# A change to a kernel

A Trainium2 kernel in Tile. Each change is traced through the code before it is run; then its result is given, and at the end why.

## The inputs

From the reference program:

~~~python
D_MODEL = 1024
BATCH = 1
SEQ = 256
DEPTH = 1
N_MIXERS = 2
D_RNN = 1280
LRU_BLOCKS = 16
LRU_BLOCK_W = D_RNN // LRU_BLOCKS
CONV_W = 4
LRU_C = 8.0
N_HEADS = 16
N_KV_HEADS = 4
HEAD_DIM = 64
GROUP = N_HEADS // N_KV_HEADS
WINDOW = 128
ATT_BLOCK = WINDOW
Q_DIM = N_HEADS * HEAD_DIM
KV_DIM = N_KV_HEADS * HEAD_DIM
QKV_DIM = Q_DIM + 2 * KV_DIM
N_GROUPS = 4
EXPERTS_PER_GROUP = 8
N_EXPERTS = N_GROUPS * EXPERTS_PER_GROUP
TOP_K = 2
D_EXPERT = 512
MOE_BLOCK = 128
ALPHA = (2 * DEPTH) ** 0.25
BETA = (8 * DEPTH) ** -0.25
LN_EPS = 1e-5
N_REC_LAYERS = (DEPTH + N_MIXERS - 1) // N_MIXERS
N_ATT_LAYERS = DEPTH // N_MIXERS
DEPTH_2 = 2
ALPHA_2 = (2 * DEPTH_2) ** 0.25
BETA_2 = (8 * DEPTH_2) ** -0.25
N_A = (DEPTH_2 + 1) // 2
N_B = DEPTH_2 // 2
D_FF = 2816
ML_HEADS = 4
ML_DQK = D_MODEL // (2 * ML_HEADS)
ML_DV = D_MODEL // ML_HEADS
ML_QK = ML_HEADS * ML_DQK
ML_PROJ = 2 * ML_QK + 2 * D_MODEL + 4 * ML_HEADS
CHUNK = 64
N_Q_HEADS = D_MODEL // HEAD_DIM
BLOCK = 128
def setup_inputs(seed=0):
    out = dict(first_inputs(seed))
    for name, value in second_inputs(seed + 1).items():
        if name != "x":
            out[name + "_2"] = value
    return out
def setup_inputs(seed=0):
    import zlib
    import numpy as np
    out = dict(_drawn_inputs(seed))
    spreads = {}
    factors = {'rec_conv_b': 2.821,
     'rec_b_r': 34.006,
     'rec_b_i': 26.102,
     'moe_b_group': 4.853,
     'moe_b_expert': 4.93,
     'ml_norm_g_2': 26.488,
     'at_sink_2': 31.648}
    for name, (base, spread) in spreads.items():
        noise = np.random.default_rng([zlib.crc32(name.encode()), seed]).standard_normal(out[name].shape)
        drawn = base * np.exp(spread * noise) if base else spread * noise
        out[name] = __import__('jax').numpy.asarray(drawn.astype(out[name].dtype))
    for name, factor in factors.items():
        out[name] = (out[name] * factor).astype(out[name].dtype)
    return out
~~~

## The kernel

This version passes the check below. Parts that the changes do not touch are left out, as marked.

~~~python
import math
from contextlib import ExitStack
import numpy as np
import concourse.bass as bass
import concourse.tile as tile
from concourse import mybir
F32 = mybir.dt.float32
F16 = mybir.dt.float16
I32 = mybir.dt.int32
AF = mybir.ActivationFunctionType
OP = mybir.AluOpType
AX = mybir.AxisListType.X
P = 128
S = 256
D = 1024
KD = D // P
NT = S // P
D_RNN = 1280
CT = D_RNN // P
BW = 80
N_EXP = 32
CAP = 32
D_EXP = 512
D_FF = 2816
NF = D_FF // P
H = 4
DV = 256
NQ = 16
HD = 64
EPS = 1e-5
ALPHA1 = 2.0 ** 0.25
ALPHA2 = 4.0 ** 0.25
WIN = 128
BIG = 1e30
SW = 256.0
SX = 16.0
SH = 4.0
SY = 4.0
CE = 2048
RAW = 2
GATE_PAIRS = [[kt for kt in range(CT)
               if any((kt * P) // BW <= n <= (kt * P + P - 1) // BW
                      for n in range((m * P) // BW, (m * P + P - 1) // BW + 1))]
              for m in range(CT)]
N_PAIRS = sum(len(x) for x in GATE_PAIRS)
GATE_M_PER_CHUNK = 5
GATE_COLS = max(sum(len(x) for x in GATE_PAIRS[m:m + GATE_M_PER_CHUNK])
                for m in range(0, CT, GATE_M_PER_CHUNK)) * P
class Stream:
    def __init__(self, nc, spool, hpool, ns, nh):
        self.nc, self.spool, self.hpool = nc, spool, hpool
        self.cap = {"s": ns, "h": nh}
        self.live = {"s": [], "h": []}
# ... lines 54 to 57 left out
        self.prep_at = 0
        self.hold = False
        self.limit = 0
        self.given = {}
        self.halves = None
    def add(self, ap, cols, kind, pool="s"):
        self.chunks.append((ap, cols, kind, pool))
        return len(self.chunks) - 1
    def _slot(self, pool, c, dtype):
        live = self.live[pool]
        while live and live[0][1]:
            live.pop(0)
        if len(live) >= self.cap[pool]:
            return None
        live.append([c, False])
        if pool == "s":
            return self.spool.tile([P, CE], F32, tag="w", name=f"ws{c}")
        if dtype == F32:
            return self.hpool.tile([P, CE], F32, tag="wp", name=f"wm{c}")
        return self.hpool.tile([P, 2, CE], F16, tag="wp", name=f"wp{c}")
    def _free(self, pool, c):
        for e in self.live[pool]:
            if e[0] == c:
                e[1] = True
    def loads(self):
        while self.dma_at < len(self.chunks):
            c = self.dma_at
            ap, cols, kind, pool = self.chunks[c]
            if pool == "h" and any(x[2] != "raw" for x in self.chunks[self.prep_at:c]):
                return
            t = self.given.get(pool) if pool not in self.cap else self._slot(pool, c, F32)
            if t is None:
                return
            self.stage[c] = t
            if c == self.halves:
                self.nc.sync.dma_start(t[:, :cols // 2], ap[:, :cols // 2])
                self.nc.sync.dma_start(t[:, cols // 2:cols], ap[:, cols // 2:])
            else:
                self.nc.sync.dma_start(t[:, :cols], ap)
            self.dma_at += 1
    def give(self, name, ap):
        self.given[name] = ap
        self.loads()
    def prep_one(self):
        c = self.prep_at
        if c >= len(self.chunks):
            return False
        ap, cols, kind, pool = self.chunks[c]
        if kind == "raw":
            self.prep_at += 1
            return True
        if c not in self.stage:
            self.loads()
            if c not in self.stage:
                return False
        t = self._slot("h", c, F16)
        if t is None:
            return False
        w = self.stage.pop(c)
        scale = kind
# ... lines 118 to 126 left out
    def pump(self, n=1):
        self.loads()
        if not self.hold:
            for _ in range(n):
                if self.prep_at >= self.limit or not self.prep_one():
                    break
        self.loads()
    def get(self, c):
        while self.prep_at <= c:
            if not self.prep_one():
                raise RuntimeError(f"chunk {c} cannot be had")
        self.loads()
        if self.chunks[c][2] == "raw":
            return self.stage[c]
        return self.pair[c]
    def done(self, c):
        if self.chunks[c][2] == "raw":
            self.stage.pop(c, None)
            if self.chunks[c][3] in self.cap:
                self._free(self.chunks[c][3], c)
        else:
            self.pair.pop(c, None)
            self._free("h", c)
class Build:
    def __init__(self, tc, ins, out, ns=7, nh=7, stages=None):
        self.tc, self.nc, self.i, self.out = tc, tc.nc, ins, out
        self.ns, self.nh = ns, nh
        self.stages = stages
    def mm3(self, ps, w, x, first, last, swap=False):
        mm = self.nc.tensor.matmul
        wh, wl = w
        xh, xl = x
        a = ((wh, xh), (wl, xh), (wh, xl))
        for n, (l, r) in enumerate(a):
            mm(ps, l, r, start=first and n == 0, stop=last and n == 2)
    def run(self):
        with ExitStack() as ctx:
            tc, nc = self.tc, self.nc
            ctx.enter_context(tc.manual_schedule())
            self.cp = ctx.enter_context(tc.tile_pool(name="cp", bufs=1))
            self.act = ctx.enter_context(tc.tile_pool(name="act", bufs=1))
            sp = ctx.enter_context(tc.tile_pool(name="sp", bufs=self.ns))
            hp = ctx.enter_context(tc.tile_pool(name="hp", bufs=self.nh))
            self.pj = ctx.enter_context(tc.tile_pool(name="pj", bufs=4, space=bass.MemoryType.PSUM))
            self.po = ctx.enter_context(tc.tile_pool(name="po", bufs=1, space=bass.MemoryType.PSUM))
# ... lines 172 to 175 left out
    def bank(self, name):
        return self.pj.tile([P, 512], F32, tag="pj", name=name)
    def plan(self):
        st, i = self.st, self.i
        self.c = {}
        def seq(key, ap, kind):
            self.c[key] = [st.add(ap[n], ap.shape[-1], kind) for n in range(ap.shape[0])]
# ... lines 183 to 199 left out
        st.halves = self.c["moe"][N_EXP // 4 - 1, "w2", 1, 3]
# ... lines 201 to 215 left out
    def const_tile(self, shape, dtype, name):
        return self.cp.tile(shape, dtype, name=name)
    def consts(self):
# ... lines 219 to 236 left out
        self.xa = self.act.tile([P, NT, D], F32, name="xa")
        nc.scalar.dma_start(self.xa, i["x_tok"])
        self.xhl = self.act.tile([P, CE], F32, name="xhl")
        xhl = self.xhl.bitcast(F16).rearrange("p (a k s) -> p a k s", a=2, k=KD)
        self.xh, self.xl = xhl[:, 0], xhl[:, 1]
        self.rr = self.act.tile([P, NT, D], F32, name="rr")
    def ln_rows(self, n):
        t = self.act.tile([P, 2, D], F32, tag="lnr", name=f"lnr{n}")
        self.nc.gpsimd.dma_start(t, self.i["ln_row"][n:n + 1].to_broadcast([P, 2, D]))
        self.lnr = t
    def rstd(self, out, var, eps):
        nc = self.nc
        nc.gpsimd.tensor_scalar_add(out, var, eps)
        nc.gpsimd.tensor_tensor(out, out, self.mhalf.to_broadcast(list(out.shape)), op=OP.pow)
    def ln_a(self, n, tt, src, rc):
        nc = self.nc
        r = self.rr[:, tt]
        mv = self.ln_stats(n, tt, r, [
            lambda h=h: nc.vector.scalar_tensor_tensor(r[:, h * 512:(h + 1) * 512], self.xa[:, tt, h * 512:(h + 1) * 512],
                                                       rc, src[h], op0=OP.mult, op1=OP.add) for h in range(2)])
        return r, mv
    def ln_stats(self, n, tt, r, make):
        nc = self.nc
        stt = self.act.tile([P, 2, 6], F32, tag="bst", bufs=2, name=f"bst{n}_{tt}")
        mv = self.act.tile([P, 3], F32, tag="mv", bufs=2, name=f"mv{n}_{tt}")
        for m in make:
            m()
        for h in range(2):
            nc.vector.bn_stats(stt[:, h], r[:, h * 512:(h + 1) * 512])
        nc.vector.bn_aggr(mv[:, 0:2], stt)
        return mv
    def ln_z(self, z, r, mv, eps):
        self.rstd(mv[:, 2:3], mv[:, 1:2], eps)
        for h in range(2):
            s = slice(h * 512, (h + 1) * 512)
            self.nc.vector.tensor_scalar(z[:, s], r[:, s], mv[:, 0:1], mv[:, 2:3], op0=OP.subtract, op1=OP.mult)
        return z
    def ln_t(self, n, tt, z, split=True, defer=False):
        nc = self.nc
        tab = self.lns if split else self.lnc
        xs = self.act.tile([P, KD, P], F32, tag="xs", bufs=2, name=f"xs{n}_{tt}")
        t0 = tt * P
        ps = [self.po.tile([P, 512], F32, tag=f"po{tt}{h}", name=f"lt{n}_{tt}{h}") for h in range(2)]
        def high(h):
            ks = slice(4 * h, 4 * h + 4)
            nc.scalar.activation(self.xh[:, ks, t0:t0 + P], xs[:, ks, :], AF.Copy)
        for h in range(2):
            for k in range(4):
                kk = 4 * h + k
                nc.tensor.transpose(ps[h][:, k * P:(k + 1) * P], z[:, kk * P:(kk + 1) * P], self.ident)
        for h in range(2):
            for k in range(4):
                kk = 4 * h + k
                src, g, b = ps[h][:, k * P:(k + 1) * P], tab[:, 0, n, kk:kk + 1], tab[:, 1, n, kk:kk + 1]
                if k == 3:
                    nc.scalar.activation(xs[:, kk, :], src, AF.Identity, scale=g, bias=b)
                else:
                    nc.vector.tensor_scalar(xs[:, kk, :], src, g, b, op0=OP.mult, op1=OP.add)
            if split and not defer:
                high(h)
        def lows():
            for h in range(2):
                ks = slice(4 * h, 4 * h + 4)
                nc.vector.tensor_tensor(self.xl[:, ks, t0:t0 + P], xs[:, ks, :], self.xh[:, ks, t0:t0 + P],
                                        op=OP.subtract)
        def both():
            high(0)
            high(1)
            lows()
        if defer:
            return xs, both
        if split:
            lows()
        return xs
    def ln_x(self, tt, z):
        nc = self.nc
        nc.gpsimd.tensor_tensor(self.xa[:, tt], z, self.lnr[:, 0], op=OP.mult)
        nc.gpsimd.tensor_tensor(self.xa[:, tt], self.xa[:, tt], self.lnr[:, 1], op=OP.add)
    def ln_final(self, tt, r, mv, eps):
        nc = self.nc
        self.rstd(mv[:, 2:3], mv[:, 1:2], eps)
        sl = [slice(h * 512, h * 512 + 512) for h in range(2)]
        for s in sl:
            nc.vector.scalar_tensor_tensor(r[:, s], r[:, s], mv[:, 0:1], self.lnr[:, 0, s], op0=OP.subtract, op1=OP.mult)
        for n, s in enumerate(sl):
            nc.vector.scalar_tensor_tensor(r[:, s], r[:, s], mv[:, 2:3], self.lnr[:, 1, s], op0=OP.mult, op1=OP.add)
            (nc.sync, nc.scalar)[n].dma_start(self.out[tt * P:(tt + 1) * P, s], r[:, s])
    def x3(self, k, ts=slice(0, S)):
        return self.xh[:, k, ts], self.xl[:, k, ts]
    def wpair(self, t, a, b):
        return t[:, 0, a:b], t[:, 1, a:b]
    def out_proj(self, n, key, yh, yl, nk, scale, alpha, fill, split=True, final=False, order=None, hooks={}):
        nc, st = self.nc, self.st
        ids = self.c[key]
        lead = min(6, nk - 1)
        po = [[self.po.tile([P, 512], F32, tag=f"po{t}{h}", name=f"po{n}_{t}{h}") for h in range(2)] for t in range(2)]
        used = {}
        def step(t, k):
            c = ids[k // 2]
            w = st.get(c)
            o = (k % 2) * D
            for h in range(2):
                self.mm3(po[t][h], (yh[:, k, t * P:(t + 1) * P], yl[:, k, t * P:(t + 1) * P]),
                         self.wpair(w, o + h * 512, o + h * 512 + 512), k == 0, k == nk - 1)
            used[c] = used.get(c, 0) + 1
            if used[c] == 4:
                st.done(c)
            if t == 0 or used[c] == 4:
                st.pump(2)
        rc, eps = alpha * scale, EPS * scale * scale
# ... lines 347 to 350 left out
        for m, (t, k) in enumerate(order):
            if m in hooks:
                hooks[m]()
            if m == len(order) - 4:
                st.hold = True
            step(t, k)
        rest = [k for k in range(nk) if (1, k) not in order]
        r0, mv0 = self.ln_a(n, 0, po[0], rc)
        if final:
            self.ln_final(0, r0, mv0, eps)
            for k in rest:
                step(1, k)
            r1, mv1 = self.ln_a(n, 1, po[1], rc)
            self.ln_final(1, r1, mv1, eps)
            return
        z0 = self.ln_z(r0, r0, mv0, eps)
        for k in rest[:-2]:
            step(1, k)
        xs0 = self.ln_t(n, 0, z0, split)
        self.ln_x(0, z0)
        step(1, nk - 2)
        step(1, nk - 1)
        r1, mv1 = self.ln_a(n, 1, po[1], rc)
        z1 = self.ln_z(r1, r1, mv1, eps)
        fill(0, 0, xs0)
        st.hold = False
        st.pump(1)
        xs1 = self.ln_t(n, 1, z1, split)
# ... lines 379 to 382 left out
    def rglru(self):
        nc, st, i = self.nc, self.st, self.i
        with ExitStack() as ctx:
            wk = ctx.enter_context(self.tc.tile_pool(name="rg", bufs=2))
            xc = wk.tile([P, CT, S], F32, bufs=1, name="xc")
            aa = wk.tile([P, CT, S], F32, bufs=1, name="aa")
            vv = wk.tile([P, CT, S], F32, bufs=1, name="vv")
            mm_ = wk.tile([P, CT, S], F32, bufs=1, name="mm_")
# ... lines 391 to 401 left out
            def proj(key, m, pump=True):
                c = self.c[key][m // 2]
                w = st.get(c)
                p = self.bank(f"pr{key}{m}")
                for k in range(KD):
                    a = ((m % 2) * KD + k) * P
                    self.mm3(p[:, :S], self.wpair(w, a, a + P), xp(k), k == 0, k == KD - 1)
                if m % 2:
                    st.done(c)
                    if pump:
                        st.pump(2)
                return p
            st.get(self.c["rec_in_r"][0])
            rp = self.rp
            g = wk.tile([P, 6, CT], F32, bufs=1, name="rgp")
# ... lines 417 to 424 left out
            xrp = [wk.tile([P, S + 4], F32, bufs=1, name=f"xrp{n}") for n in range(3)]
# ... lines 426 to 429 left out
            def gate(m):
# ... lines 431 to 444 left out
                tr = wk.tile([P, S], F32, name=f"tr{m}", tag="tr")
                ti = wk.tile([P, S], F32, name=f"ti{m}", tag="ti")
# ... lines 447 to 454 left out
            def conv(m, p):
                t = xrp[m % 3]
                nc.scalar.activation(t[:, 3:3 + S], p[:, :S], AF.Copy, scale=inv)
                x = xc[:, m]
                nc.vector.tensor_scalar(x, t[:, 0:S], rp[:, cw, m:m + 1], rp[:, cb, m:m + 1], op0=OP.mult, op1=OP.add)
                for k in range(1, 4):
                    nc.vector.scalar_tensor_tensor(x, t[:, k:k + S], rp[:, cw + k, m:m + 1], x, op0=OP.mult, op1=OP.add)
# ... lines 462 to 472 left out
            def gelu(m):
                gl[m] = wk.tile([P, S], F32, name=f"gl{m}", tag="tr")
                nc.scalar.activation(gl[m], ps.pop(m)[:, :S], AF.Gelu_apprx_tanh, scale=inv)
            yb = {}
            def mix(m):
                nc.vector.tensor_tensor(vv[:, m], vv[:, m], mm_[:, m], op=OP.mult)
                nc.vector.tensor_tensor_scan(vv[:, m], aa[:, m], vv[:, m], 0.0, op0=OP.mult, op1=OP.add)
                yb[m] = wk.tile([P, S], F32, name=f"yy{m}", tag="ti")
                nc.vector.scalar_tensor_tensor(yb[m], vv[:, m], 0.5 * SY, gl[m], op0=OP.mult, op1=OP.mult)
                nc.scalar.activation(yh[:, m], yb[m], AF.Copy)
            def low(m):
                nc.vector.tensor_tensor(yl[:, m], yb[m], yh[:, m], op=OP.subtract)
# ... lines 485 to 499 left out
            self.xs = {}
            def fill(tt, part, xs):
                self.xs[tt] = xs
                if part == 1:
                    return
                for k in range(KD):
                    nc.tensor.matmul(self.logits[:, tt * 36:tt * 36 + 36], xs[:, k], self.wr[:, k], start=k == 0,
                                     stop=k == KD - 1)
            self.wr = self.act.tile([P, KD, 36], F32, name="wr")
            nc.scalar.dma_start(self.wr, i["moe_r"])
            self.out_proj(0, "rec_out", yh, yl, CT, SY * SW, ALPHA1, fill, split=False)
    def softplus(self, pool, z, shape, name):
        nc = self.nc
        t = [pool.tile(shape, F32, bufs=1, name=f"{name}{n}") for n in range(4)]
        self.log1pexp(t, z)
        nc.vector.scalar_tensor_tensor(t[3], z, 0.0, t[2], op0=OP.max, op1=OP.add)
        return t[3]
    def log1pexp(self, t, z):
        nc = self.nc
        V = nc.vector
# ... lines 520 to 529 left out
    def router_consts(self):
        nc = self.nc
        V = nc.vector
        T = lambda shape, name: self.cp.tile(shape, F32, name=name)
# ... lines 534 to 547 left out
    def router(self, wk):
        nc = self.nc
        T = lambda shape, name: wk.tile(shape, F32, bufs=1, name=name)
        V = nc.vector
        jf, jm, ones = self.jf, self.jm, self.ones
        L = T([P, NT, 36], "L")
        V.tensor_tensor(L, self.logits[:, :72].rearrange("p (t n) -> p t n", t=NT),
                        self.rb[:, None, :].to_broadcast([P, NT, 36]), op=OP.add)
        G = L[:, :, 0:4]
        def first_max(x, n, o, name):
            m, f, c = T([P, NT, 1], name + "m"), T([P, NT, 1], name + "f"), T([P, NT, n], name + "c")
            V.tensor_reduce(m, x, axis=AX, op=OP.max)
            for t in range(NT):
                V.scalar_tensor_tensor(c[:, t], x[:, t], m[:, t], jm[:, 0:n], op0=OP.is_equal, op1=OP.mult)
            V.tensor_reduce(f, c, axis=AX, op=OP.min)
            for t in range(NT):
                V.tensor_scalar(o[:, t], jm[:, 0:n], f[:, t], None, op0=OP.is_equal)
            return m
        go = T([P, NT, 4], "go")
        gm = first_max(G, 4, go, "g")
        M = T([P, 3, NT, 32], "M")
        X = T([P, NT, 32], "X")
# ... lines 570 to 587 left out
        R = p[:, 0:64].rearrange("p (t e) -> p t e", t=NT)
# ... lines 589 to 593 left out
        slot = T([P, NT, 2], "slot")
# ... lines 595 to 599 left out
        def gates():
            gg = T([P, NT, 1], "gg")
            V.tensor_reduce(gg, ge, axis=AX, op=OP.add)
            V.reciprocal(gg, gg)
            V.tensor_scalar(gt[:, :, 0:1], gt[:, :, 1:2], 1.0, None, op0=OP.add)
            V.reciprocal(gt[:, :, 0:1], gt[:, :, 0:1])
            V.tensor_tensor(gt[:, :, 0:1], gt[:, :, 0:1], gg, op=OP.mult)
            V.tensor_tensor(gt[:, :, 1:2], gt[:, :, 1:2], gt[:, :, 0:1], op=OP.mult)
        def spill():
# ... lines 609 to 618 left out
            flag = wk.tile([P, 1], I32, bufs=1, name="flag")
# ... lines 620 to 622 left out
    def moe(self, fill):
        nc, st, i = self.nc, self.st, self.i
        V = nc.vector
        with ExitStack() as ctx:
            wk = ctx.enter_context(self.tc.tile_pool(name="mo", bufs=2))
            flat = lambda t: t.rearrange("p a b -> p (a b)")
            acc = wk.tile([P, NT, D], F32, bufs=1, name="acc")
            yb = wk.tile([P, 2, D], F32, bufs=1, name="yb")
            hx = wk.tile([P, 4, D_EXP], F32, bufs=1, name="hx")
            slot, gt, gates, spill = self.router(wk)
            lnr = self.act.tile([P, 2, D], F32, tag="lnr", name="lnrw")
            for n, t in (("hx", flat(hx)), ("acc", flat(acc)), ("xhl", self.xhl), ("y", flat(yb)), ("r", flat(self.rr)),
                         ("lnr", flat(lnr))):
                st.give(n, t)
            nq = N_EXP // 4
            jq = self.jq
            sq = wk.tile([P, nq, NT, 2], F32, bufs=1, name="sq")
            for q in range(nq):
                V.tensor_scalar(sq[:, q], slot, float(-P * q), None, op0=OP.add)
            nc.scalar.dma_start(self.sk, i["at_sink"].to_broadcast([P, NQ // 2, 4]))
            def select(q):
                oh = wk.tile([P, NT, P], F32, name=f"oh{q}", tag="oh")
                og = wk.tile([P, NT, P], F32, name=f"og{q}", tag="og")
                t2 = wk.tile([P, NT, P], F32, name=f"ot{q}", tag="ot")
# ... lines 647 to 650 left out
                xg = wk.tile([P, KD, P], F32, name=f"xg{q}", tag="xg")
                for h in range(2):
                    p = self.bank(f"xg{q}_{h}")
                    for k in range(4):
                        kk = 4 * h + k
# ... lines 656 to 661 left out
                for t in range(NT):
                    V.tensor_scalar(og[:, t], og[:, t], gt[:, t, 0:1], None, op0=OP.mult)
                    V.scalar_tensor_tensor(og[:, t], t2[:, t], gt[:, t, 1:2], og[:, t], op0=OP.mult, op1=OP.add)
                p = self.bank(f"st{q}")
                for t in range(NT):
                    nc.tensor.transpose(p[:, t * P:(t + 1) * P], og[:, t], self.ident)
                sT = wk.tile([P, S], F32, name=f"sT{q}", tag="sT")
                nc.scalar.activation(sT, p[:, :S], AF.Copy)
                return xg, sT
            def quad_in(q, xg):
                hp = {}
                for m in ("w1", "w3"):
                    hp[m] = self.bank(f"h{m}{q}")
                for h in range(2):
                    for m in ("w1", "w3"):
                        ws = [st.get(self.c["moe"][q, m, h, e]) for e in range(4)]
                        for k in range(4):
                            for e in range(4):
                                r = slice(e * CAP, (e + 1) * CAP)
                                nc.tensor.matmul(hp[m][r, :], xg[:, 4 * h + k, r], ws[e][:, k * 512:(k + 1) * 512],
                                                 start=h == 0 and k == 0, stop=h == 1 and k == 3)
                        for e in range(4):
                            st.done(self.c["moe"][q, m, h, e])
# ... lines 685 to 689 left out
            def quad_t(q, hd):
                p = self.bank(f"ht{q}")
                for k in range(4):
                    nc.tensor.transpose(p[:, k * P:(k + 1) * P], hd[:, k * P:(k + 1) * P], self.ident)
                hT = hx[:, 2 + q % 2].rearrange("p (k s) -> p k s", k=4)
                nc.scalar.activation(hT, p.rearrange("p (k s) -> p k s", k=4), AF.Copy)
                return hT
            def quad_out(q, hT, sT):
                yp = [self.po.tile([P, 512], F32, tag=f"po0{n}", name=f"yp{q}_{n}") for n in range(2)]
                for h in range(2):
                    ws = [st.get(self.c["moe"][q, "w2", h, e]) for e in range(4)]
                    if q == nq - 1 and h == 1:
                        steps = [[(e, k) for e in (0, 1)] for k in (0, 1)] + [[(2, 0)], [(2, 1), (3, 0)], [(3, 1)]]
                    else:
                        steps = [[(e, k) for e in range(4)] for k in range(2)]
                    for step in steps:
                        for n in range(2):
                            for e, k in step:
                                r = slice(e * CAP, (e + 1) * CAP)
                                nc.tensor.matmul(yp[n][r, :], hT[:, 2 * h + k, r],
                                                 ws[e][:, k * D + n * 512:k * D + n * 512 + 512],
                                                 start=h == 0 and k == 0, stop=h == 1 and k == 1)
                    for e in range(4):
                        st.done(self.c["moe"][q, "w2", h, e])
                    st.loads()
                y = yb[:, q % 2]
                for n in range(2):
                    nc.scalar.activation(y[:, n * 512:(n + 1) * 512], yp[n], AF.Copy)
                return y
            def combine_mm(q, y, sT, t, n):
                last = q == nq - 1
                c = self.po.tile([P, 512], F32, tag=f"po{1 - t if last else 1}{n}", name=f"cb{q}_{t}{n}")
                nc.tensor.matmul(c, sT[:, t * P:(t + 1) * P], y[:, n * 512:(n + 1) * 512], start=True, stop=True)
                return c
            def combine_add(c, t, n):
                s = slice(n * 512, (n + 1) * 512)
                V.tensor_tensor(acc[:, t, s], acc[:, t, s], c, op=OP.add)
            def combine(q, y, sT):
                for t in range(NT):
                    for n in range(2):
                        combine_add(combine_mm(q, y, sT, t, n), t, n)
            nxt = select(0)
            prev = None
            for q in range(nq):
                xg, sT = nxt
                hd = quad_in(q, xg)
                if q + 1 < nq:
                    nxt = select(q + 1)
                if prev:
                    combine(*prev)
                hT = quad_t(q, hd)
                if q == nq - 1:
                    st.limit = len(st.chunks)
                prev = (q, quad_out(q, hT, sT), sT)
# ... lines 744 to 747 left out
                if q == 3:
                    self.ln_rows(1)
            st.hold = True
            c = {(t, n): combine_mm(*prev, t, n) for t in range(NT) for n in range(2)}
            stt = wk.tile([P, NT, 2, 6], F32, bufs=1, name="mst")
            mv = wk.tile([P, NT, 3], F32, bufs=1, name="mmv")
            def stat(t, n):
                combine_add(c[t, n], t, n)
                V.bn_stats(stt[:, t, n], acc[:, t, n * 512:(n + 1) * 512])
            def agg(t):
                V.bn_aggr(mv[:, t, 0:2], stt[:, t])
                self.rstd(mv[:, t, 2:3], mv[:, t, 1:2], EPS)
            def norm(t):
                for n in range(2):
                    s = slice(n * 512, (n + 1) * 512)
                    V.tensor_scalar(self.rr[:, t, s], acc[:, t, s], mv[:, t, 0:1], mv[:, t, 2:3], op0=OP.subtract,
                                    op1=OP.mult)
            stat(0, 0)
            stat(0, 1)
            agg(0)
            stat(1, 0)
            norm(0)
            stat(1, 1)
            agg(1)
            xs0, split0 = self.ln_t(1, 0, self.rr[:, 0], defer=True)
            norm(1)
            for part in range(RAW):
                fill(0, part, xs0)
            xs1, split1 = self.ln_t(1, 1, self.rr[:, 1], defer=True)
            for t in range(NT):
                self.ln_x(t, self.rr[:, t])
            split0()
            split1()
            for part in range(RAW):
                fill(1, part, xs1)
            st.hold = False
            st.pump(2)
    def overflow(self, wk, acc, hx, yb, gov, flag):
        nc, i = self.nc, self.i
        V = nc.vector
        n = nc.values_load(flag[0:1, 0:1], min_val=0, max_val=2 * S)
        with self.tc.If(n > 0):
            hT = yb[:, 1].rearrange("p (k s) -> p k s", k=4)
            sg = hx[:, 0, 0:S]
            g2 = wk.tile([P, NT, N_EXP], F32, bufs=1, name="ovg")
            wb = [hx[:, 1], hx[:, 3]]
            with self.tc.For_i(0, N_EXP, 1) as e:
                flat = {m: i["moe_" + m][bass.ds(e, 1)].rearrange("a h p c -> p (a h) c") for m in ("w1", "w3", "w2")}
                for f in range(4):
                    ps = self.bank(f"ovp{f}")
                    for n_, m in enumerate(("w1", "w3")):
                        for h in range(2):
# ... lines 800 to 808 left out
                for nn in range(2):
                    ps = [self.bank(f"ovo{nn}{t}") for t in range(NT)]
                    for f in range(4):
                        nc.sync.dma_start(wb[f % 2], flat["w2"][:, f // 2, (f % 2) * D + nn * 512:(f % 2) * D + nn * 512 + 512])
# ... lines 813 to 819 left out
    def ffn_fill(self, f):
        st = self.st
        self.__dict__.setdefault("jb", {})
        def fill(tt, part, xs):
            for j in range(2 * part, 2 * part + 2):
                w = st.get(self.c["ffn_in", f][j])
                if tt == 0:
                    self.jb[f, j] = self.bank(f"j{f}_{j}")
                for a in range(2):
                    self.ffn_mm(self.jb[f, j], w, a, slice(tt * P, (tt + 1) * P))
                if tt == 1:
                    st.done(self.c["ffn_in", f][j])
                    if j < 3:
                        st.pump(1)
        return fill
    def raw_fill(self, f):
        st = self.st
        self.__dict__.setdefault("jb", {})
        def fill(tt, j, xs):
            c = self.c["ffn_in", f][j]
            w = st.get(c)
            if tt == 0:
                self.jb[f, j] = self.bank(f"j{f}_{j}")
            for a in range(2):
                o = a * S + tt * P
                for k in range(KD):
                    b = (k * 2 + a) * P
                    self.nc.tensor.matmul(self.jb[f, j][:, o:o + P], w[:, b:b + P], xs[:, k], start=k == 0,
                                          stop=k == KD - 1)
            if tt == 1:
                st.done(c)
        return fill
    def ffn_mm(self, p, w, a, ts):
        for k in range(KD):
            o = (k * 2 + a) * P
            self.mm3(p[:, a * S + ts.start:a * S + ts.stop], self.wpair(w, o, o + P), self.x3(k, ts), k == 0,
                     k == KD - 1)
    def ffn(self, f, n, nfill, final=False):
        nc, st = self.nc, self.st
        with ExitStack() as ctx:
            wk = ctx.enter_context(self.tc.tile_pool(name=f"ff{f}", bufs=3))
            self.ln_rows(n)
            hh = wk.tile([P, NF, S], F16, bufs=1, name=f"hh{f}")
            hl = wk.tile([P, NF, S], F16, bufs=1, name=f"hl{f}")
            hv = {}
            def evac(j, p):
                inv = 1.0 / (SX if f == 0 and j < RAW else SX * SW)
                sg = wk.tile([P, S], F32, name=f"sg{f}_{j}", tag="sg")
                nc.scalar.activation(sg, p[:, :S], AF.Silu, scale=inv)
                hv[j] = wk.tile([P, S], F32, name=f"hv{f}_{j}", tag="hv")
                nc.vector.scalar_tensor_tensor(hv[j], p[:, S:], SH * inv, sg, op0=OP.mult, op1=OP.mult)
                if j:
                    split(j - 1)
            def split(j):
                nc.scalar.activation(hh[:, j], hv[j], AF.Copy)
                nc.vector.tensor_tensor(hl[:, j], hv[j], hh[:, j], op=OP.subtract)
# ... lines 876 to 889 left out
    def ml_fill(self):
        st = self.st
        self.mb = {}
        def fill(tt, part, xs):
            ts = slice(tt * P, (tt + 1) * P)
            if tt == 0:
                for n in (0, 1) if part == 0 else (2, 3):
                    self.mb[n] = self.bank(f"mb{n}")
            if part == 0:
                c = self.c["ml_g"][0]
                w = st.get(c)
                for a in range(2):
                    for k in range(KD):
                        o = (k * 2 + a) * 64
                        self.mm3(self.mb[0][0:64, a * S + tt * P:a * S + (tt + 1) * P], self.wpair(w, o, o + 64),
                                 self.x3(k, ts), k == 0, k == KD - 1)
                if tt == 1:
                    st.done(c)
                    self.ml_gates()
            for m in (0, 1) if part == 0 else (2, 3, 4, 5):
                self.qk_mm(self.mb[1 + m // 2], m, ts, "ml_qk", tt == 1)
        return fill
    def ml_gates(self):
        V = self.nc.vector
        inv = 1.0 / (SX * SW)
        self.gz = self.act.tile([64, S], F32, name="gz")
        self.gi = self.act.tile([64, S], F32, name="gi")
        V.tensor_scalar(self.gz, self.mb[0][0:64, 0:S], inv, self.gb[:, 0:1], op0=OP.mult, op1=OP.add)
        V.tensor_scalar(self.gi, self.mb[0][0:64, S:2 * S], inv, self.gb[:, 1:2], op0=OP.mult, op1=OP.add)
        self.st.pump(1)
        self.st.hold = True
    def qk_mm(self, p, m, ts, key, last):
        st = self.st
        c = self.c[key][m // 2]
        w = st.get(c)
        b = (m % 2) * S
        for k in range(KD):
            o = ((m % 2) * KD + k) * P
            self.mm3(p[:, b + ts.start:b + ts.stop], self.wpair(w, o, o + P), self.x3(k, ts), k == 0, k == KD - 1)
        if last and m % 2:
            st.done(c)
            st.pump(1)
    def mlstm(self, n, nfill):
        nc, st, i = self.nc, self.st, self.i
        V = nc.vector
        inv = 1.0 / (SX * SW)
        with ExitStack() as ctx:
            wk = ctx.enter_context(self.tc.tile_pool(name="ml", bufs=2))
            self.ln_rows(n)
            one = lambda shape, name, dtype=F32: wk.tile(shape, dtype, bufs=1, name=name)
# ... lines 940 to 955 left out
            def scan(out, a, b, op0, op1):
                V.tensor_tensor_scan(out[0:32], a[0:32], b[0:32], 0.0, op0=op0, op1=op1)
                V.tensor_tensor_scan(out[32:64, ::-1], a[32:64, ::-1], b[32:64, ::-1], 0.0, op0=op0, op1=op1)
            evac = lambda dst, p, sc: nc.scalar.activation(dst, p.rearrange("p (h s) -> p h s", h=2), AF.Copy, scale=sc)
            ks = inv * (D // (2 * H)) ** -0.5
            evac(qT[:, 0:2], self.mb[1], inv)
            evac(qT[:, 2:4], self.mb[2], inv)
            evac(kT[:, 0:2], self.mb[3], ks)
            st.hold = False
            st.pump(1)
            scan(gg, ones, lf, OP.mult, OP.add)
            V.tensor_tensor(bb, bb, gg, op=OP.subtract)
            scan(mm, bb, bb, OP.max, OP.max)
            V.tensor_tensor(gg, gg, mm, op=OP.add)
            nc.scalar.activation(gg, gg, AF.Exp, scale=-1.0)
            st.pump(1)
            pk = self.bank("mk6")
            for m in (6, 7):
                self.qk_mm(pk, m, slice(0, S), "ml_qk", True)
            evac(kT[:, 2:4], pk, ks)
            def tok_proj(h, j):
                c = self.c["ml_vo"][2 * h + j]
                w = st.get(c)
                p = self.bank(f"vo{h}{j}")
                for t in range(NT):
                    for k in range(KD):
                        self.mm3(p[:, t * DV:(t + 1) * DV], self.x3(k, slice(t * P, (t + 1) * P)),
                                 self.wpair(w, k * DV, (k + 1) * DV), k == 0, k == KD - 1)
                st.done(c)
                st.pump(2)
                return p
# ... lines 987 to 989 left out
            def emit_v(h):
                p = tok_proj(h, 0)
                vE[h] = wk.tile([P, NT, DV + 1], F32, name=f"vE{h}", tag="vE")
                nc.gpsimd.memset(vE[h][:, :, DV:DV + 1], 1.0)
                nc.scalar.activation(vE[h][:, :, 0:DV], p.rearrange("p (t d) -> p t d", t=NT), AF.Copy, scale=inv)
            def emit_w(h):
                pm = self.bank(f"pm{h}")
                for d in range(2):
                    r = 32 * d + h
                    nc.tensor.matmul(pm[:, d * S:(d + 1) * S], self.ident[0:64, r:r + 1].to_broadcast([64, P]), mm,
                                     start=True, stop=True)
                ps = self.bank(f"ps{h}")
                for s in range(NT):
                    nc.tensor.matmul(ps[:, s * S:(s + 1) * S], kT[:, h, s * P:(s + 1) * P], qT[:, h], start=True,
                                     stop=True)
                w = wk.tile([P, 2, 3, P], F32, name=f"W{h}", tag="W")
                W[h] = w
                for d in range(2):
                    r = 32 * d + h
                    b = d * S
                    full = (0, 1) if d == 0 else (1, 0)
                    for t in range(NT):
                        V.scalar_tensor_tensor(w[:, d, t], pm[:, b + t * P:b + (t + 1) * P], bc(t, r), hiF[:, d],
                                               op0=OP.subtract, op1=OP.max)
                    V.tensor_scalar(w[:, d, 2], pm[:, b + full[1] * P:b + (full[1] + 1) * P], bc(full[0], r), 0.0,
                                    op0=OP.subtract, op1=OP.max)
                nc.scalar.activation(w, w, AF.Exp, scale=-1.0)
                for d in range(2):
                    for t in range(NT):
                        V.tensor_tensor(w[:, d, t], w[:, d, t], ps[:, t * S + t * P:t * S + t * P + P], op=OP.mult)
                    s, tt = (0, 1) if d == 0 else (1, 0)
                    V.tensor_tensor(w[:, d, 2], w[:, d, 2], ps[:, s * S + tt * P:s * S + tt * P + P], op=OP.mult)
            def emit_o(h):
                p = tok_proj(h, 1)
                o = wk.tile([P, NT, DV], F32, name=f"og{h}", tag="og")
                nc.scalar.activation(o, p.rearrange("p (t d) -> p t d", t=NT), AF.Tanh, scale=0.5 * inv)
                for t in range(NT):
                    V.scalar_tensor_tensor(o[:, t], o[:, t], 1.0, ng[:, h * DV:(h + 1) * DV], op0=OP.add, op1=OP.mult)
                og[h] = o
            def emit_pv(h, alt=False):
                w, v = W[h], vE[h]
                pv = {}
                for t in range(NT):
                    for d in range(2):
                        if alt:
                            p = self.bank(f"pv{h}{t}{d}")
                        else:
                            p = self.po.tile([P, 512], F32, tag=f"po{t}{d}", name=f"pv{h}{t}{d}")
                        both = (t == 1 and d == 0) or (t == 0 and d == 1)
                        nc.tensor.matmul(p[:, 0:DV + 1], w[:, d, t], v[:, t], start=True, stop=not both)
                        if both:
                            nc.tensor.matmul(p[:, 0:DV + 1], w[:, d, 2], v[:, 1 - t], start=False, stop=True)
                        pv[t, d] = p
                return pv
            def emit_h(h, pv):
                hn = wk.tile([P, NT, DV], F32, name=f"hn{h}", tag="hn")
                st6 = wk.tile([P, NT, 6], F32, name=f"ms{h}", tag="ms")
                mv = wk.tile([P, NT, 2], F32, name=f"mv{h}", tag="mvh")
                rs = wk.tile([P, NT], F32, name=f"rs{h}", tag="rsh")
                dn = wk.tile([P, NT, 2], F32, name=f"dn{h}", tag="dn")
# ... lines 1050 to 1067 left out
            def emit_y(h, hn):
                p = self.bank(f"my{h}")
                for k in range(2):
                    for t in range(NT):
                        nc.tensor.transpose(p[:, k * S + t * P:k * S + (t + 1) * P], hn[:, t, k * P:(k + 1) * P],
                                            self.ident)
                pr = p.rearrange("p (k s) -> p k s", k=2)
                s = slice(2 * h, 2 * h + 2)
                nc.scalar.activation(yh[:, s], pr, AF.Copy, scale=0.5 * SY)
                V.scalar_tensor_tensor(yl[:, s], pr, 0.5 * SY, yh[:, s], op0=OP.mult, op1=OP.subtract)
            emit_v(0)
            pc = self.bank("pcols")
            for n_, src in ((0, bb), (2, gg)):
                for t in range(NT):
                    nc.tensor.transpose(pc[:, (n_ + t) * 64:(n_ + t + 1) * 64], src[:, t * P:(t + 1) * P],
                                        self.ident[0:64, 0:64])
            V.tensor_copy(cols, pc[:, 0:256].rearrange("p (a b) -> p a b", a=4))
            emit_w(0)
            emit_o(0)
            hn = None
            for h in range(H - 1):
                emit_v(h + 1)
                emit_w(h + 1)
                emit_o(h + 1)
                pv = emit_pv(h)
                if hn is not None:
                    emit_y(h - 1, hn)
                if h == H - 2:
                    pv3 = emit_pv(h + 1, True)
                hn = emit_h(h, pv)
            hn2, hn = hn, emit_h(H - 1, pv3)
# ... lines 1099 to 1101 left out
    def at_fill(self):
        self.ab = {}
        def fill(tt, part, xs):
            ts = slice(tt * P, (tt + 1) * P)
            for m in range(4 * part, 4 * part + 4):
                if tt == 0 and m % 2 == 0:
                    self.ab[m // 2] = self.bank(f"ab{m}")
                self.qk_mm(self.ab[m // 2], m, ts, "at_qkv", tt == 1)
        return fill
    def attention(self, n, nfill):
        nc, st, i = self.nc, self.st, self.i
        V = nc.vector
        inv = 1.0 / (SX * SW)
        NPR = NQ // 2
        with ExitStack() as ctx:
            wk = ctx.enter_context(self.tc.tile_pool(name="at", bufs=2))
            self.ln_rows(n)
            one = lambda shape, name, dtype=F32: wk.tile(shape, dtype, bufs=1, name=name)
# ... lines 1120 to 1126 left out
            nv = wk.tile([P, 2, 3 * P], F32, tag="abt", name="nv")[:, 0]
# ... lines 1128 to 1132 left out
            def evac_qk(dst, p, scale):
                nc.scalar.activation(dst, p.rearrange("p (h s) -> p h s", h=2), AF.Copy, scale=scale)
# ... lines 1135 to 1138 left out
            def q_proj(m2):
                p = self.bank(f"aq{m2}")
                for m in range(2 * m2 + 2, 2 * m2 + 4):
                    self.qk_mm(p, m, slice(0, S), "at_qkv", True)
                evac_qk(qT[:, 2 * m2:2 * m2 + 2], p, qs)
            def v_proj():
                c = self.c["at_qkv"][5]
                w = st.get(c)
                p = self.bank("av")
                for t in range(NT):
                    for k in range(KD):
                        self.mm3(p[:, t * S:(t + 1) * S], self.x3(k, slice(t * P, (t + 1) * P)),
                                 self.wpair(w, k * S, (k + 1) * S), k == 0, k == KD - 1)
                st.done(c)
                st.pump(2)
                nc.scalar.activation(vv, p.rearrange("p (t d) -> p t d", t=NT), AF.Copy, scale=inv)
            def heads(pr):
                kt, x = divmod(pr, 4)
                return 8 * kt + x, 8 * kt + 4 + x
            E_, R_, PT = {}, {}, {}
            def score(pr):
                kt = pr // 4
                if pr % 2:
                    e = self.act.tile([P, D], F32, tag="xs", bufs=2, name=f"ae{pr}")
                else:
                    e = self.rr[:, pr // 2 % 2]
                e = e.rearrange("p (t a s) -> p t a s", t=NT, a=2)
                sm = wk.tile([P, 6, 4], F32, name=f"asm{pr}", tag="asm", bufs=4)
                bt = wk.tile([P, 2, 3 * P], F32, name=f"abt{pr}", tag="abt")
# ... lines 1168 to 1170 left out
                for a in range(2):
                    ps[a] = self.po.tile([P, 512], F32, tag=f"po{pr % 2}{a}", name=f"asc{pr}{a}")
# ... lines 1173 to 1192 left out
            DG = {}
            def diag(pr):
                sm = R_.pop(pr)
                V.tensor_tensor(sm[:, 4], sm[:, 4], sm[:, 3], op=OP.add)
                V.reciprocal(sm[:, 5], sm[:, 4])
                dg = wk.tile([P, 4, P], F32, name=f"adg{pr}", tag="adg")
                for c in range(4):
                    V.tensor_scalar(dg[:, c], self.ident, sm[:, 5, c:c + 1], None, op0=OP.mult)
                DG[pr] = dg
            def turn(pr):
                e, dg = E_.pop(pr), DG.pop(pr)
                for a in range(2):
                    p = self.bank(f"apt{pr}{a}")
                    for s in range(NT):
                        for t in range(NT):
                            nc.tensor.matmul(p[:, s * S + t * P:s * S + (t + 1) * P], e[:, t, a, s * P:(s + 1) * P],
                                             dg[:, 2 * t + a], start=True, stop=True)
                    x = wk.tile([P, NT, S], F32, name=f"apT{pr}{a}", tag="apT", bufs=4)
                    nc.scalar.activation(x, p.rearrange("p (s t) -> p s t", s=NT), AF.Copy)
                    PT[pr, a] = x
            AO = {}
            def av(pr):
                kt = pr // 4
                p = self.bank(f"ao{pr}")
                for a in range(2):
                    g = 2 * kt + a
                    for s in range(NT):
                        nc.tensor.matmul(p[a * HD:(a + 1) * HD, :S], vv[:, s, g * HD:(g + 1) * HD], PT[pr, a][:, s],
                                         start=s == 0, stop=s == NT - 1)
                nc.scalar.activation(oh[:, pr], p[:, :S], AF.Copy, scale=SY)
                AO[pr] = p
            def low(pr):
                V.scalar_tensor_tensor(ol[:, pr], AO.pop(pr)[:, :S], SY, oh[:, pr], op0=OP.mult, op1=OP.subtract)
# ... lines 1226 to 1258 left out
    def body(self):
        self.rglru()
        self.moe(self.raw_fill(0))
        self.ffn(0, 2, self.ml_fill())
        self.mlstm(3, self.ffn_fill(1))
        self.ffn(1, 4, self.ffn_fill(2))
        self.ffn(2, 5, self.at_fill())
        self.attention(6, self.ffn_fill(3))
        self.ffn(3, 7, None, final=True)
def tiles(w, cols=P):
    k, m = w.shape
    return w.reshape(k // P, P, m // cols, cols).transpose(2, 1, 0, 3)
def pack2(t):
    n, p, k, c = t.shape
    return t.reshape(n // 2, 2, p, k, c).transpose(0, 2, 1, 3, 4).reshape(n // 2, p, 2 * k * c)
def rows2(w):
    k, m = w.shape
    return w.reshape(k // (2 * P), 2, P, m).transpose(0, 2, 1, 3).reshape(k // (2 * P), P, 2 * m)
def cols_of(v):
    return v.reshape(-1, P).T
# ... lines 1279 to 1349 left out
def kernel(**inputs):
    import concourse.bacc as bacc
    from concourse.bass_utils import run_bass_kernel_spmd
    arrays = layout(**inputs)
    nc = bacc.Bacc("TRN2", target_bir_lowering=False, num_devices=1)
    ins = {n: nc.dram_tensor("in_" + n, a.shape, mybir.dt.from_np(a.dtype), kind="ExternalInput").ap()
           for n, a in arrays.items()}
    out = nc.dram_tensor("out_0_dram", (S, D), F32, kind="ExternalOutput").ap()
    with tile.TileContext(nc) as tc:
        Build(tc, ins, out).run()
    r = run_bass_kernel_spmd(nc, [{"in_" + n: a for n, a in arrays.items()}], core_ids=[0])
    return r.results[0]["out_0_dram"].reshape(1, S, D)
~~~

## The check

Each version is built for the chip and then run in the instruction-level simulator with its race detector on. The run must end, and the outputs must be finite and agree with the reference within bounds. A version can fail by a data race, a semaphore race, a deadlock, NaN or inf, wrong values, a read of memory that it has not written, or a refusal by the build. The simulator fills memory that was never written with NaN and refuses most reads of bytes that still belong to an earlier tile. Tile gives a tile its slot at its first write; tiles of one tag take their slots in the order in which the code first writes them, while other ready work may be reordered; a deadlock over slots is found when the kernel is built. The race detector takes semaphore waits and drains, with what follows from them, as order. Queue order serves between TensorE's matmuls and transposes, except in the row-tile case below; on another engine it does not order a compute instruction's write after an earlier compute instruction's read, whatever the distance. It also counts as data races, when nothing orders them, two engines on one PSUM bank and 32-partition quadrant, reads included; two matmuls from different row tiles of one tiling mode into one bank and quadrant; and two Pool instructions in which different Q7 cores both read or both write the same 16 partitions, the cores being counted from each operand's start partition. A wait on an engine's compute instruction covers its earlier compute instructions. Most reads of SBUF or PSUM bytes last written under another tensor's name are refused, padding included.

## Change 1, to the kernel above

~~~diff
--- before.py
+++ after.py
@@ -288,7 +288,7 @@
             for k in range(4):
                 kk = 4 * h + k
                 src, g, b = ps[h][:, k * P:(k + 1) * P], tab[:, 0, n, kk:kk + 1], tab[:, 1, n, kk:kk + 1]
-                if k == 3:
+                if k == 3 or defer and k == 1:
                     nc.scalar.activation(xs[:, kk, :], src, AF.Identity, scale=g, bias=b)
                 else:
                     nc.vector.tensor_scalar(xs[:, kk, :], src, g, b, op0=OP.mult, op1=OP.add)
@@ -717,8 +717,10 @@
                     nc.scalar.activation(y[:, n * 512:(n + 1) * 512], yp[n], AF.Copy)
                 return y
             def combine_mm(q, y, sT, t, n):
-                last = q == nq - 1
-                c = self.po.tile([P, 512], F32, tag=f"po{1 - t if last else 1}{n}", name=f"cb{q}_{t}{n}")
+                if q == nq - 1 and t == 1:
+                    c = self.bank(f"cb{q}_{t}{n}")
+                else:
+                    c = self.po.tile([P, 512], F32, tag=f"po1{n}", name=f"cb{q}_{t}{n}")
                 nc.tensor.matmul(c, sT[:, t * P:(t + 1) * P], y[:, n * 512:(n + 1) * 512], start=True, stop=True)
                 return c
             def combine_add(c, t, n):
@@ -767,13 +769,14 @@
             agg(0)
             stat(1, 0)
             norm(0)
+            xs0, split0 = self.ln_t(1, 0, self.rr[:, 0], defer=True)
             stat(1, 1)
             agg(1)
-            xs0, split0 = self.ln_t(1, 0, self.rr[:, 0], defer=True)
             norm(1)
-            for part in range(RAW):
+            fill(0, 0, xs0)
+            xs1, split1 = self.ln_t(1, 1, self.rr[:, 1], defer=True)
+            for part in range(1, RAW):
                 fill(0, part, xs0)
-            xs1, split1 = self.ln_t(1, 1, self.rr[:, 1], defer=True)
             for t in range(NT):
                 self.ln_x(t, self.rr[:, t])
             split0()
@@ -969,6 +972,7 @@
             V.tensor_tensor(gg, gg, mm, op=OP.add)
             nc.scalar.activation(gg, gg, AF.Exp, scale=-1.0)
             st.pump(1)
+            st.hold = True
             pk = self.bank("mk6")
             for m in (6, 7):
                 self.qk_mm(pk, m, slice(0, S), "ml_qk", True)
@@ -1083,6 +1087,7 @@
                                         self.ident[0:64, 0:64])
             V.tensor_copy(cols, pc[:, 0:256].rearrange("p (a b) -> p a b", a=4))
             emit_w(0)
+            st.hold = False
             emit_o(0)
             hn = None
             for h in range(H - 1):
~~~

### Trace

1. The hunks in order.
- H1, `ln_t`: with `defer`, column block k=1 of each `ps[h]` is evacuated by ScalarE instead of VectorE. Touches banks `po{tt}{h}` and `xs[:, 1]`, `xs[:, 5]`.
- H2, `combine_mm`: at q=7, t=1 goes to two `pj` banks and t=0 to `po10`, `po11`. Before, t=1 used `po00`, `po01`.
- H3, tail of `moe`: `ln_t(1, 0)` moves ahead of `stat(1, 1)`; `ln_t(1, 1)` moves between `fill(0, 0)` and `fill(0, 1)`. Touches tags `po**`, `pj`, `xs`, chunks `ffn_in`.
- H4, `mlstm`: `st.hold = True` before `mk6`.
- H5, `mlstm`: `st.hold = False` after `emit_w(0)`. H4 and H5 touch stream pools `w` and `wp`.

2. H1, legality and order. The operands have the k == 3 form: `src` is fp32 PSUM [128, 128], `scale=g` and `bias=b` are [128, 1] pointers from `tab`, the output is fp32 SBUF. The Trainium skill, "PSUM — Partial Sum Buffer", lets ScalarE read PSUM and warns that two engines on one bank and quadrant collide, reads included. The readers of `ps[h]` now run V, A, V, A for k = 0..3. Do they collide? All four read one Tile tile with no critical section, and Tile serializes any same-bank pair of two engines within a tensor. Each wait points to an earlier-written instruction, so no cycle forms. Both branches compute `src*g + b`. `defer=True` appears only in the two `moe` calls; `out_proj` is untouched.

3. H2, trips q = 0..6. `nq = 32 // 4 = 8`. For q = 0, 3 and 6 the tag is `po1{n}`, as `1 - t if last else 1` gave. Unchanged.

4. H2, trip q = 7. The comprehension writes (0,0) to `po10`, (0,1) to `po11`, (1,0) and (1,1) to `pj`. `po10` and `po11` were last held by `cb6_10`, `cb6_11`, read by `combine_add` inside `combine(*prev)` before `quad_t(7)`. Free.
Are two `pj` slots (bufs=4) obtainable? Earlier `pj` tiles: `hw17`, `hw37`, read in the tail of `quad_in` (lines 685 to 689, left out, but they yield `hd`, which `quad_t` reads); `ht7`, read by the `hT` copy in `quad_t`. `select` is not called at q = 7. `self.logits` is not shown being allocated; the router consumed it into `L`. `overflow` takes `ovp`/`ovo` banks and its call is not printed. All printed readers precede the new matmuls. Each new tile is written by `matmul(c, ..., start=True, stop=True)` over all 512 columns and 128 partitions, so nothing stale is read.

5. H3, does the moved `ln_t(1, 0)` wait on something written later? It allocates `po00` and `po01`. With the old `combine_mm`, `po01` would hold `cb7_11`, read only in `stat(1, 1)`, now after the `ln_t`. Its VectorE evacuations would then precede the release on the same engine. H2 removes this: `po00`, `po01` were last held by `yp7_0`, `yp7_1`, released by `activation(y[:, ...], yp[n], AF.Copy)` at the end of `quad_out`. Those copies precede the combine matmuls. No cycle.

6. H3, data for the moved call. `ln_t(1, 0)` reads `self.rr[:, 0]`, written in both halves by `norm(0)` one line above. `norm(0)` needs `mv[:, 0]` from `agg(0)`, still earlier. `stat(1, 1)` reads `cb7_11` and `acc[:, 1, 512:]`; `ln_t` touches neither. With `defer`, `high` and `lows` are postponed, so `xh` and `xl` are first written in `split0()`, whose place is unchanged. `xhl` was given to the stream as staging.

7. H3, `pj` count by hand. Writes in order: `cb7_10`, `cb7_11`, `j0_0` (`fill(0, 0)`, `tt == 0`), `j0_1` (`fill(0, 1)`). `cb7_10` is read in `stat(1, 0)` and `cb7_11` in `stat(1, 1)`, both written before `fill(0, 0)`. Even unreleased, the four fit in four slots. `range(1, RAW)` is `[1]`, so the fills are (0,0), (0,1), then (1,0), (1,1): the same four in the same relative order.

8. H3, `ln_t(1, 1)`. It takes `po10`, `po11`, held by `cb7_00`, `cb7_01`, read in `stat(0, 0)` and `stat(0, 1)`. It reads `rr[:, 1]`, written by `norm(1)` two lines above. Tag `xs` has bufs=2: `xs1_0`, then `xs1_1`. `xs1_0` is still read by `fill(0, 1)` and `split0()` after `xs1_1` is written; two live tiles in two slots. The earlier holders `xs0_0`, `xs0_1` were read by the logits matmuls of `rglru`'s `fill`, and `xs1_0` already needed one of those slots before `stat`'s successors finished. No printed line in `moe` reads `self.xs`.

9. H3, written-bits. The transposes into `lt1_10`, `lt1_11` now sit between `fill(0, 0)` and `fill(0, 1)` on TensorE. Could they clear the bits of an open group? Each group in `raw_fill` runs k = 0..7 with `start=k == 0`, `stop=k == KD - 1` inside one call, and the `j` tiles are in other banks than `po1*`. No group is open across the insertion.

10. H4 and H5, stream state. `hold` is read only in `pump`: `if not self.hold` skips `prep_one`, while `self.loads()` still runs. Held pumps: `st.pump(1)` in `qk_mm` at m = 7, and `st.pump(2)` in `tok_proj(0, 0)`. `emit_w` has no stream call. `get` does not read `hold`: `while self.prep_at <= c` prepares on demand.
Can `get` raise "cannot be had"? Chunks wanted under hold are `ml_qk[3]` (6 // 2 = 3) and `ml_vo[0]`, then `ml_vo[1]` just after release. `prep_one` fails only without a stage or an `h` slot (cap 7). `_slot` pops finished entries from the front. Held pumps shorten the lookahead, so fewer prepared pairs are live. Each consumer calls `st.done(c)` before the next `get`: `ml_qk[3]` at m = 7, `ml_vo[0]` in `tok_proj`. Stage slots hold chunks from `prep_at` onward in order, so the chunk at `prep_at` is staged first. The chunk order in `plan` and the tail of `prep_one` are left out.

11. H4 and H5, after release. `emit_o(0)` gets `ml_vo[1]`, then `st.pump(2)` is active again. Each `tok_proj` consumes one chunk and prepares two, so the lookahead recovers over h = 0..2. A conversion emitted inside `get` depends on its DMA and on a `wp` slot whose matmuls were written earlier, so it points backward only. Values do not depend on when a chunk is converted.

12. Space. No SBUF tile and no PSUM tag is added; `pj` stays at 4 banks and `po` at 4 tags, 8 banks.

13. Weighing. No fault was reached. The riskiest new access is the earlier write of `lt1_00`, `lt1_01` into `po00`, `po01`, which would close a slot cycle with `stat(1, 1)`; `c = self.bank(f"cb{q}_{t}{n}")` for q = 7, t = 1 closes it. Next come the `pj` count of step 7 and the on-demand `get` of step 10, which rest partly on unprinted lines. The version is expected to pass.

Verdict before the run: it passes the check (chance of passing: 88 in 100).

### Result

The version passed the check.

## Why change 1 passed

A near version deadlocked:

~~~text
DeadlockException: Deadlock detected!
Tile lt1_01_3260 (needed by I-3265, InstMatmult from kernel.py::286) is waiting for a slot of tag 'po01' of pool 'po' (bufs=1); all of that tag's slots are held by cb7_11_3243.
Tile ws219_3382 (needed by I-3383, InstDMACopy from kernel.py::96) is waiting for a slot of tag 'w' of pool 'sp' (bufs=7); all of that tag's slots are held by ws212_3151, ws213_3153, ws214_3171, ws215_3227, ws216_3229, ws217_3231, ws218_3233.
If the tiles on a line above must be live at the same time, raise bufs= for their tag or give some of them another tag.
  line 1359, in kernel: with tile.TileContext(nc) as tc:
~~~

From that version to this one:

~~~diff
--- before.py
+++ after.py
@@ -38,5 +38,5 @@
 SY = 4.0
 CE = 2048
-RAW = 3
+RAW = 2
 GATE_PAIRS = [[kt for kt in range(CT)
                if any((kt * P) // BW <= n <= (kt * P + P - 1) // BW
@@ -718,6 +718,8 @@
                 return y
             def combine_mm(q, y, sT, t, n):
-                last = q == nq - 1
-                c = self.po.tile([P, 512], F32, tag=f"po{1 - t if last else 1}{n}", name=f"cb{q}_{t}{n}")
+                if q == nq - 1 and t == 1:
+                    c = self.bank(f"cb{q}_{t}{n}")
+                else:
+                    c = self.po.tile([P, 512], F32, tag=f"po1{n}", name=f"cb{q}_{t}{n}")
                 nc.tensor.matmul(c, sT[:, t * P:(t + 1) * P], y[:, n * 512:(n + 1) * 512], start=True, stop=True)
                 return c
@@ -971,4 +973,5 @@
             nc.scalar.activation(gg, gg, AF.Exp, scale=-1.0)
             st.pump(1)
+            st.hold = True
             pk = self.bank("mk6")
             for m in (6, 7):
@@ -1085,4 +1088,5 @@
             V.tensor_copy(cols, pc[:, 0:256].rearrange("p (a b) -> p a b", a=4))
             emit_w(0)
+            st.hold = False
             emit_o(0)
             hn = None
~~~

The weakest place is the earlier `ln_t(1, 0, self.rr[:, 0], defer=True)`, whose transposes write `po00` and `po01` (bufs=1) ahead of `stat(1, 1)`. The deciding rule comes from the code and the message: a one-slot tag cannot take a new tile while its holder's reader is written later and cannot run first.

The near version kept ``tag=f"po{1 - t if last else 1}{n}"``, which at q = 7, t = 1, n = 1 gives `po01`. The message names that pair: `lt1_01_3260` waits for `po01`, held by `cb7_11_3243`. The only reader of `cb7_11` is `combine_add` in `stat(1, 1)`, written on VectorE after the `ln_t` evacuations, which need the blocked transposes. `po00` is not named: `cb7_10` was read earlier, in `stat(1, 0)`. The `ws219` line is likely a consequence; the message does not tie it to the cycle. Tile found this while building, so no program resulted.

Here `c = self.bank(f"cb{q}_{t}{n}")` moves t = 1 to `pj`, so `po00` and `po01` were last held by `yp7_0` and `yp7_1`, released by the copies ending `quad_out`. In the original kernel the same tag line was safe because `ln_t(1, 0)` followed `stat(1, 1)`. The near version differs in other lines too; the old tag line with only this reordering was not run.

On a chip. No chip run of this version is shown, and a pass in the simulator leaves that open.

The trace in hindsight. Step 5 decided it: it named `po01` and its holder `cb7_11`, as the near version's message does, the late reader `stat(1, 1)`, and H2, whose `self.bank` line removes the cycle. Steps 4 and 7 rested on left-out lines (the tail of `quad_in`, the allocation of `self.logits`, the call of `overflow`); step 10 rested on `plan` and the tail of `prep_one`. The pass settles, for build and simulator, that the `pj` slots were obtainable, that `get` under `st.hold` did not raise, and that the alternating PSUM readers of step 2 were ordered.

To carry over. When a call that allocates a bufs=1 PSUM tag is moved earlier, find the tile then holding each such tag and check that its last reader is still written before the new first write; if the reader now follows work on its engine that needs the new tile, the build can deadlock, as the near version's did.
